# A change to a kernel

A Trainium2 kernel in raw Bass. Each change is traced through the code before it is run; then its result is given, and at the end why.

## The inputs

From the reference program:

~~~python
D_MODEL = 1024
BATCH = 1
SEQ = 1024
DEPTH = 2
CHUNK = 64
N_META = 16
N_A_LAYERS = DEPTH // 2
N_B_LAYERS = DEPTH - N_A_LAYERS
GDN_HEADS = 8
GDN_HEAD_DIM = 128
GDN_WIDTH = GDN_HEADS * GDN_HEAD_DIM
CONV_WIDTH = 4
SB_HEADS = 16
SB_HEAD_DIM = 64
SB_WIDTH = SB_HEADS * SB_HEAD_DIM
SB_BLOCK = 128
D_FF = -(-(8 * D_MODEL) // (3 * 256)) * 256
GDN_IN_COLS = 4 * GDN_WIDTH + 2 * GDN_HEADS
EPS = 1e-6
kernel_name = "yoco_gdn_stickbreaking_hybrid"
_drawn_inputs = setup_inputs
def setup_inputs(seed: int = 0) -> dict:
    key = jax.random.key(seed)
    ks = jax.random.split(key, 20)
    f32 = jnp.float32
    dense = lambda k, shape, fan_in: jax.random.normal(k, shape, f32) * (fan_in ** -0.5)
    gain = lambda k, shape: 1.0 + 0.02 * jax.random.normal(k, shape, f32)
    dt = jnp.exp(jax.random.uniform(ks[5], (N_A_LAYERS, GDN_HEADS), f32, math.log(1e-3), math.log(1e-1)))
    return {
        "x": jax.random.normal(ks[0], (BATCH, SEQ, D_MODEL), f32),
        "meta_tokens": jax.random.normal(ks[1], (N_META, D_MODEL), f32),
        "gdn_norm_g": gain(ks[2], (N_A_LAYERS, D_MODEL)),
        "gdn_w_in": dense(ks[3], (N_A_LAYERS, D_MODEL, GDN_IN_COLS), D_MODEL),
        "gdn_conv_w": dense(ks[4], (N_A_LAYERS, CONV_WIDTH, 3 * GDN_WIDTH), CONV_WIDTH),
        "gdn_a_log": jnp.log(jax.random.uniform(ks[6], (N_A_LAYERS, GDN_HEADS), f32, 1.0, 16.0)),
        "gdn_dt_bias": dt + jnp.log(-jnp.expm1(-dt)),
        "gdn_onorm_g": gain(ks[7], (N_A_LAYERS, GDN_HEAD_DIM)),
        "gdn_w_out": dense(ks[8], (N_A_LAYERS, GDN_WIDTH, D_MODEL), GDN_WIDTH),
        "kv_norm_g": gain(ks[9], (D_MODEL,)),
        "w_kv": dense(ks[10], (D_MODEL, 2 * SB_WIDTH), D_MODEL),
        "sb_norm_g": gain(ks[11], (N_B_LAYERS, D_MODEL)),
        "sb_w_q": dense(ks[12], (N_B_LAYERS, D_MODEL, SB_WIDTH), D_MODEL),
        "sb_w_o": dense(ks[13], (N_B_LAYERS, SB_WIDTH, D_MODEL), SB_WIDTH),
        "ffn_norm_g": gain(ks[14], (DEPTH, D_MODEL)),
        "ffn_w_gate_up": dense(ks[15], (DEPTH, D_MODEL, 2 * D_FF), D_MODEL),
        "ffn_w_down": dense(ks[16], (DEPTH, D_FF, D_MODEL), D_FF),
        "final_norm_g": gain(ks[17], (D_MODEL,)),
    }
def setup_inputs(seed=0):
    import zlib
    import numpy as np
    out = dict(_drawn_inputs(seed))
    spreads = {}
    factors = {'gdn_onorm_g': 4.438,
     'kv_norm_g': 5.395,
     'sb_norm_g': 8.0,
     'ffn_norm_g': 3.021,
     'final_norm_g': 2.872}
    for name, (base, spread) in spreads.items():
        noise = np.random.default_rng([zlib.crc32(name.encode()), seed]).standard_normal(out[name].shape)
        drawn = base * np.exp(spread * noise) if base else spread * noise
        out[name] = __import__('jax').numpy.asarray(drawn.astype(out[name].dtype))
    for name, factor in factors.items():
        out[name] = (out[name] * factor).astype(out[name].dtype)
    return out
~~~

## The kernel

This version passes the check below. Parts that the changes do not touch are left out, as marked.

~~~python
import concourse.bass as bass
from concourse import mybir
from contextlib import ExitStack
F32 = mybir.dt.float32
F32R = mybir.dt.float32r
BF16 = mybir.dt.bfloat16
ALU = mybir.AluOpType
ACT = mybir.ActivationFunctionType
D = 1024
KT = D // 128
SEQ = 1024
META = 16
L = SEQ + META
# ... lines 14 to 16 left out
C = 104
NC = L // C
HG = 4
GW = HG * C
# ... lines 21 to 23 left out
QB = SEQ // 128
PAIRS = 8
# ... lines 26 to 46 left out
SMALL = 16
def level_blocks(b):
    full = C // (2 * b)
# ... lines 50 to 60 stand in the diff
          gdn_w_out, kv_norm_g, w_kv, sb_norm_g, sb_w_q, sb_w_o, ffn_norm_g, ffn_w_gate_up,
          ffn_w_down, final_norm_g, out):
    ds = bass.ds
    s_in = nc.dram_tensor("s_in", (NC, 128, 32 * C), F32).ap()
    s_kv = nc.dram_tensor("s_kv", (16, 128, L), F32).ap()
    s_q = nc.dram_tensor("s_q", (8, 128, SEQ), F32).ap()
# ... lines 67 to 75 left out
    with ctx:
        def sem(name):
            return ctx.enter_context(nc.semaphore(name))
# ... lines 79 to 81 left out
        XH = keep("XH", [128, KT, L], F32R)
        XL = keep("XL", [128, KT, L], F32R)
        ident = keep("ident", [128, 128])
# ... lines 85 to 88 left out
        identb = keep("identb", [128, 128], BF16)
        maskb = keep("maskb", [128, 128], BF16)
# ... lines 91 to 121 left out
        with ExitStack() as a:
# ... lines 123 to 130 left out
            B = [{n: core(f"{n}{g}", s) for n, s in [
                ("sq", [128, 2, GW]), ("rr", [128, 2, GW]), ("EG", [128, GW]),
                ("KQ", [128, 2, GW]), ("dec", [128, GW]), ("Qd", [128, GW]), ("NT", [C, GW]),
                ("attn", [C, GW]), ("LT", [C, LTB, GW]), ("U", [C, GW]), ("T", [C, GW]),
                ("X", [C, GW]), ("V", [C, 512]), ("K", [C, 512]), ("Kd", [C, 512]),
                ("Ke", [C, 512]), ("u", [C, 512]), ("S", [128, 512]),
                ("o", [128, GW]), ("kdx", [C, HG])]} for g in range(2)]
            for b in B:
                b["tg"], b["WT"], b["on"] = b["X"], b["dec"], b["Qd"]
# ... lines 140 to 153 stand in the diff
        raw_in = [sem(f"raw_in{s}") for s in range(6)]
        w_hi = sem("w_hi")
        w_lo = sem("w_lo")
        mm_chunk = sem("mm_chunk")
        taken = sem("taken")
        d_mm = sem("d_mm")
        d_add = sem("d_add")
        sq_r, ss_r, r_r, xn_r, xh_r, xl_r = (sem(n) for n in (
            "sq_r", "ss_r", "r_r", "xn_r", "xh_r", "xl_r"))
        ssln, cin0, c_dt = sem("ssln"), sem("cin0"), sem("c_dt")
        x_in, p_in, cst, cst2, x_tr, x_cpa, x_cpv, p_tr, p_cp = (sem(n) for n in (
            "x_in", "p_in", "cst", "cst2", "x_tr", "x_cpa", "x_cpv", "p_tr", "p_cp"))
        ab_in, ab_h, ab_l, ab_mm, ab_cp, sml = (sem(n) for n in (
            "ab_in", "ab_h", "ab_l", "ab_mm", "ab_cp", "sml"))
        conv = sem("conv")
        ob = sem("ob")
        stored = [sem("stored0"), sem("stored1")]
        silu_g, act_a, act_h, act_l = (sem(n) for n in ("silu_g", "act_a", "act_h", "act_l"))
        o_tr, o_cpa, o_cpv, o_out = sem("o_tr"), sem("o_cpa"), sem("o_cpv"), [sem("o_out0"), sem("o_out1")]
        block = ctx.enter_context(nc.Block())
        NORMS, n0 = {}, 0
        for name, chs, col in (("gdn", ALL_CH, GN), ("f0", ALL_CH, FN), ("kv", ALL_CH, KVN),
                               ("sb", SEQ_NCH, SBN), ("f1", SEQ_NCH, FN + 8), ("fin", SEQ_NCH, FIN)):
            NORMS[name] = (chs, n0, col)
            n0 += len(chs)
        XL0 = {n: NORMS[n][1] for n in NORMS}
# ... lines 180 to 192 stand in the diff
        def slot3(t):
            return t[:, :].rearrange("p (k n) -> p k n", k=KT)
        def ffn_jobs(layer, g, last=False):
            gu, dn = w_gu[layer], w_dn[layer]
            col = g * 256
            return [gu[:, :, ds(FF + col, 128)], gu[:, :, ds(col + 128, 128)],
                    gu[:, :, ds(FF + col + 128, 128)],
                    None if last else gu[:, :, ds(col + 256, 128)], (dn, g * 2), (dn, g * 2 + 1)]
        @block.sync
        def _(sp):
# ... lines 203 to 208 left out
            sp.dma_start(xin[0:META, 8, :], meta_tokens).then_inc(x_in, 16)
# ... lines 210 to 244 left out
            def ffn(ph, layer):
                sp.wait_ge(w_lo, ph.job0)
                sp.dma_start(slot3(raw[0]), w_gu[layer][:, :, 0:128]).then_inc(raw_in[0], 16)
                def group(g, first, last):
                    for i, src in enumerate(ffn_jobs(layer, g, last)):
                        if src is None:
                            continue
                        s = (1 + i - (last and i > 3)) % 6
                        if not (first and s):
                            sp.wait_ge(w_lo, g * 6 + (ph.job0 + 1 + i - (last and i > 3) - 5))
                        dst = raw[s]
                        if isinstance(src, tuple):
                            sp.dma_start(dst[:, :], src[0][ds(src[1], 1)].rearrange("a p n -> p (a n)")).then_inc(raw_in[s], 16)
                        else:
                            sp.dma_start(slot3(dst), src).then_inc(raw_in[s], 16)
                group(0, True, False)
                with sp.Fori(1, FG - 1) as g:
                    group(g, False, False)
                group(FG - 1, False, True)
            plain(P_GO)
            ffn(P_F0, 0)
            plain(P_KV)
            plain(P_Q)
# ... lines 268 to 284 stand in the diff
                sp.wait_ge(o_cpa, t + 1)
                sp.wait_ge(o_cpv, t + 1)
                sp.dma_start(out[0, t * 128:(t + 1) * 128, :], fo[:, t % 2, :]).then_inc(o_out[t % 2], 16)
            for b in range(2):
                sp.wait_ge(o_out[b], 16 * QB // 2)
# ... lines 290 to 292 left out
        def _(pool):
            pool.memset(ones[:, :], 1.0).then_inc(cst, 1)
            pool.memset(ident[:, :], 0.0).then_inc(cst, 1)
# ... lines 296 to 298 left out
            pool.memset(maskb[:, :], NEG).then_inc(cst, 1)
            pool.memset(identb[:, :], 0.0).then_inc(cst, 1)
# ... lines 301 to 343 left out
            with pool.Fori(0, NC) as c:
# ... lines 345 to 353 left out
                for g in range(2):
# ... lines 355 to 357 left out
                    src = Xc[:, 0:16, :].rearrange("p (w h) j -> p w h j", w=2)[:, :, hs, :]
                    pool.tensor_tensor(b["sq"][:, :, :].rearrange("p w (h j) -> p w h j", h=HG), src, src,
                                       ALU.mult).then_inc(cs["sq"][g], 1)
                    pool.wait_ge(cs["gb"][g], c)
                    pool.tensor_tensor(b["tg"][:, :].rearrange("p (h j) -> p h j", h=HG),
                                       tri[:, :].unsqueeze(1).broadcast_to([C, HG, C]),
                                       cur[:, 32 + HG * g:32 + HG * g + HG].unsqueeze(2).broadcast_to([C, HG, C]),
                                       ALU.mult).then_inc(cs["tg"][g], 1)
# ... lines 366 to 377 left out
                for v in range(LEVELS):
                    for g in range(2):
# ... lines 380 to 392 left out
                        if v == 2:
# ... lines 394 to 399 left out
                            pool.tensor_tensor(b["Ke"][:, :].rearrange("p (h d) -> p h d", h=HG), k3,
                                               cur[:, 24 + HG * g:24 + HG * g + HG].unsqueeze(2).broadcast_to([C, HG, 128]),
                                               ALU.mult).then_inc(cs["kde"][g], 1)
                for g in range(2):
# ... lines 404 to 407 left out
                    pool.tensor_tensor(s3, s3, egl.broadcast_to([128, HG, 128]), ALU.mult).then_inc(cs["sm2"][g], 1)
                for g in range(2):
                    b = B[g]
                    pool.wait_ge(cs["oc"][g], c + 1)
                    pool.tensor_tensor(b["sq"][:, 0, :], b["o"][:, :], b["o"][:, :], ALU.mult).then_inc(cs["osq"][g], 1)
            for g in range(2):
                pool.wait_ge(cs["ol"][g], NC)
            with pool.Fori(0, 4) as i:
                for s in range(4):
                    pool.wait_ge(taken, i * 12 + (TAKEN0[P_KV] + 3 * (s + 1)))
                    pool.dma_start(s_kv[ds(i * 4 + s, 1)].rearrange("a p n -> p (a n)"), obuf[:, s % 2, :]).then_inc(stored[s % 2], 16)
            with pool.Fori(0, 2) as i:
                for s in range(4):
                    pool.wait_ge(taken, i * 8 + (TAKEN0[P_Q] + 2 * (s + 1)))
                    pool.dma_start(s_q[ds(i * 4 + s, 1)].rearrange("a p n -> p (a n)"), obuf[:, s % 2, 0:SEQ]).then_inc(stored[s % 2], 16)
            for b in range(2):
                pool.wait_ge(stored[b], 16 * 28)
# ... lines 425 to 430 stand in the diff
                act.wait_ge(raw_in[s], count)
                act.activation(WH[s][:, :], raw[s][:, :], ACT.Copy).then_inc(w_hi, 1)
            def norm(name, h_ready):
                chs, n0, _ = NORMS[name]
                for j, (t0, n) in enumerate(chs):
                    h_ready(act, j)
                    act.wait_ge(ss_r, n0 + j)
                    act.activation(sqb[:, :, 0:n], hT[:, :, t0:t0 + n], ACT.Square).then_inc(sq_r, 1)
                    act.wait_ge(ss_r, n0 + j + 1)
                    if n0 + j >= 2:
                        act.wait_ge(xn_r, n0 + j - 1)
                    r = rs[:, (n0 + j) % 2, 0:n]
                    act.activation(r, PS[:, j, 0:n], ACT.Ln, bias=epsc[:, 0:1], scale=1.0 / D).then_inc(ssln, 1)
                    act.wait_ge(ssln, n0 + j + 1)
                    act.activation(r, r, ACT.Exp, scale=-0.5).then_inc(r_r, 1)
                    act.wait_ge(xn_r, n0 + j + 1)
                    if name != "fin":
                        act.activation(XH[:, :, t0:t0 + n], xnb[:, :, 0:n], ACT.Copy).then_inc(xh_r, 1)
# ... lines 449 to 461 left out
            def in_job(h, s, last):
                b = s % 2
                for ch, (t0, n) in enumerate(ALL_CH):
                    act.wait_ge(mm_chunk, h * 12 + (3 * s + ch + 1))
                    src = PS[:, 3 * b + ch, 0:n]
# ... lines 467 to 491 left out
            act.activation(sm[:, :, 0:8], PS[0:C, 7, 0:8 * NC].rearrange("p (c h) -> p c h", h=8), ACT.Copy).then_inc(sml, 1)
            act.wait_ge(sml, 14)
            act.activation(t80[3][:, :, :], sm[:, :, 0:8], ACT.Exp).then_inc(sml, 1)
            with act.Fori(0, NC) as c:
                for g in range(2):
                    b = B[g]
                    act.wait_ge(cs["ss"][g], c + 1)
                    act.wait_ge(cs["on1"][g], c)
                    act.activation(b["rr"][:, :, :], PS[:, 4 * g:4 * g + 2, 0:GW], ACT.Ln, bias=epsc[:, 0:1]).then_inc(cs["rn"][g], 1)
                    act.wait_ge(cs["rn"][g], c * 2 + 1)
                    act.activation(b["rr"][:, :, :], b["rr"][:, :, :], ACT.Exp, scale=-0.5).then_inc(cs["rn"][g], 1)
                    act.wait_ge(cs["gb"][g], c + 1)
                    act.wait_ge(cs["sm2"][g], c)
                    act.activation(b["EG"][:, :], PS[:, 4 * g + 2, 0:GW], ACT.Exp).then_inc(cs["eg"][g], 1)
                for g in range(2):
                    b = B[g]
                    act.wait_ge(cs["dmm"][g], c + 1)
                    act.activation(b["kdx"][:, :], b["kdx"][:, :], ACT.Exp).then_inc(cs["dec"][g], 1)
                    act.activation(b["dec"][0:C, :], b["dec"][0:C, :], ACT.Exp).then_inc(cs["dec"][g], 1)
# ... lines 511 to 518 stand in the diff
                        act.wait_ge(cs["x"][g], c * (LEVELS - 1) + v + 1)
                        act.activation(b["X"][:, :], PS[0:C, 4 * g + 1, 0:GW], ACT.Copy).then_inc(cs["xc"][g], 1)
                for g in range(2):
                    b = B[g]
                    act.wait_ge(cs["wt"][g], c + 1)
                    act.activation(b["WT"][:, :], PS[:, 4 * g, 0:GW], ACT.Copy).then_inc(cs["wtc"][g], 1)
                for g in range(2):
                    b = B[g]
                    act.wait_ge(cs["op"][g], c + 1)
                    act.activation(b["o"][:, :], PS[:, 4 * g + 2, 0:GW], ACT.Copy).then_inc(cs["oc"][g], 1)
                for g in range(2):
                    b = B[g]
                    act.wait_ge(cs["oss"][g], c + 1)
                    act.activation(b["rr"][:, 0, :], PS[:, 4 * g, 0:GW], ACT.Ln, bias=epsc[:, 0:1], scale=1.0 / GD).then_inc(cs["orn"][g], 1)
                    act.wait_ge(cs["orn"][g], c * 2 + 1)
                    act.activation(b["rr"][:, 0, :], b["rr"][:, 0, :], ACT.Exp, scale=-0.5).then_inc(cs["orn"][g], 1)
                for g in range(2):
                    b = B[g]
                    act.wait_ge(cs["on2"][g], c + 1)
                    act.activation(XH[:, HG * g:HG * g + HG, ds(c * C, C)],
                                   b["on"][:, :].rearrange("p (h j) -> p h j", h=HG), ACT.Copy).then_inc(cs["oh"][g], 1)
# ... lines 540 to 549 left out
            def ffn(ph, layer, name, h_ready):
                nch, chs = ph.nch, ph.chunks
                t00 = chs[0][0]
                W = chs[-1][0] + chs[-1][1] - t00
# ... lines 554 to 592 left out
            def project(ph, name, tiles0):
                act.wait_ge(xl_r, XL0[name] + len(NORMS[name][0]))
                for l in range(ph.jobs):
                    b = l % 2
                    act.wait_ge(stored[b], 16 * ((tiles0 + l) // 2))
                    for ch, (t0, n) in enumerate(ph.chunks):
                        o0 = t0 - ph.chunks[0][0]
                        act.wait_ge(mm_chunk, ph.mm0 + ph.nch * l + ch + 1)
                        act.activation(obuf[:, b, o0:o0 + n], PS[:, ph.nch * b + ch, 0:n], ACT.Copy).then_inc(taken, 1)
# ... lines 602 to 605 left out
            project(P_KV, "kv", 32)
            first_splits(P_Q)
            for b in range(2):
# ... lines 609 to 654 stand in the diff
            ffn(P_F1, 1, "f1", lambda e, j: e.wait_ge(taken, TAKEN0[P_O] + P_O.mm))
            act.wait_ge(d_mm, 24 * FG + 16 * FG)
            norm("fin", lambda e, j: e.wait_ge(d_add, 24 * FG + 16 * (FG - 1) + 8 * (j // 2 + 1)))
            for t in range(QB):
# ... lines 659 to 661 left out
                act.activation(fo[:, t % 2, 0:512], PS[:, 4 + 2 * (t % 2), :], ACT.Copy).then_inc(o_cpa, 1)
        @block.vector
        def _(dve):
            own = {"n": 0}
            def norm(name):
                chs, n0, col = NORMS[name]
                for j, (t0, n) in enumerate(chs):
                    dve.wait_ge(r_r, n0 + j + 1)
                    if name != "fin" and n0 + j:
                        dve.wait_ge(xl_r, n0 + j)
                        dve.wait_ge(xh_r, n0 + j)
                    if name == "fin":
                        for m in range(KT):
                            dst = hT[:, m, t0:t0 + n]
# ... lines 676 to 687 left out
            def lo(s, count):
# ... lines 689 to 749 left out
            with dve.Fori(0, NC) as c:
                dve.wait_ge(c_cur, c + 1)
                dve.wait_ge(c_load, c * 16 + 16)
                for g in range(2):
# ... lines 754 to 760 left out
                    gb = v3(PS[0:C, 4 * g + 2, 0:GW])
                    dve.tensor_tensor(v3(b["dec"][0:C, :]), gb, gj.broadcast_to([C, HG, C]), ALU.subtract)
# ... lines 763 to 806 left out
                    dve.tensor_tensor(b["S"][:, :], PS[:, 4 * g + 3, :], b["S"][:, :], ALU.add).then_inc(cs["snew"][g], 1)
# ... lines 808 to 812 left out
                    dve.tensor_tensor(b["on"][:, :], b["o"][:, :], b["rr"][:, 0, :], ALU.mult).then_inc(cs["on1"][g], 1)
                    dve.wait_ge(cs["on1"][g], c + 1)
                    dve.scalar_tensor_tensor(b["on"][:, :], b["on"][:, :], pvec[:, ON:ON + 1],
                                             Gt[:, HG * g:HG * g + HG, :].rearrange("p h j -> p (h j)"),
                                             ALU.mult, ALU.mult).then_inc(cs["on2"][g], 1)
                for g in range(2):
# ... lines 819 to 821 left out
                    dst = slice(HG * g, HG * g + HG)
                    dve.tensor_tensor(XL[:, dst, ds(c * C, C)], v3(b["on"][:, :]),
                                      XH[:, dst, ds(c * C, C)].bitcast(F32), ALU.subtract).then_inc(cs["ol"][g], 1)
            def add_phase(ph):
                for s in range(4):
                    lo(s, ph.job0 + s + 1)
                for l in range(ph.jobs):
                    for ch, (t0, n) in enumerate(ph.chunks):
                        dve.wait_ge(mm_chunk, ph.mm0 + ph.nch * l + ch + 1)
                        dst = hT[:, l, t0:t0 + n]
# ... lines 832 to 834 left out
            def ffn(ph, layer):
                nch, chs = ph.nch, ph.chunks
                t00 = chs[0][0]
                W = chs[-1][0] + chs[-1][1] - t00
# ... lines 839 to 859 left out
                def body(g, nxt):
# ... lines 861 to 866 left out
                    for u in range(DU):
# ... lines 868 to 872 left out
                        dst = hT[:, m, t0:t0 + n]
                        dve.tensor_tensor(dst, PS[:, banks[u % len(banks)], 0:n], dst, ALU.add).then_inc(d_add, 1)
# ... lines 875 to 882 left out
            for g in range(2):
                dve.wait_ge(cs["ol"][g], NC)
            add_phase(P_GO)
            ffn(P_F0, 0)
            for s in range(4):
                lo(s, P_KV.job0 + s + 1)
            norm("kv")
            for l in range(P_KV.jobs - 4):
                lo(l % 4, P_KV.job0 + l + 5)
            for s in range(4):
                lo(s, P_Q.job0 + s + 1)
            norm("sb")
# ... lines 895 to 929 stand in the diff
            for t in range(QB):
                dve.wait_ge(o_tr, 2 * t + 2)
                if t >= 2:
# ... lines 933 to 935 left out
        def _(pe):
            def norm(name):
                chs, n0, _ = NORMS[name]
                for j, (t0, n) in enumerate(chs):
                    pe.wait_ge(sq_r, n0 + j + 1)
# ... lines 941 to 943 left out
            def chunk(s, bank, t0, n):
                for k in range(KT):
                    wh, wl = WH[s][:, 128 * k:128 * k + 128], WL[s][:, 128 * k:128 * k + 128]
                    xh, xl = XH[:, k, t0:t0 + n], XL[:, k, t0:t0 + n]
# ... lines 948 to 973 left out
            for c in range(NC):
                for k in range(KT):
                    xh, xl = XH[:, k, c * C:(c + 1) * C], XL[:, k, c * C:(c + 1) * C]
# ... lines 977 to 996 left out
            with pe.Fori(0, NC) as c:
# ... lines 998 to 1007 left out
                for g in range(2):
# ... lines 1009 to 1014 left out
                    m.then_inc(cs["kk"][g], 1)
                    pe.wait_ge(cs["dm"][g], c + 1)
                    pe.wait_ge(cs["eg"][g], c + 1)
# ... lines 1018 to 1020 left out
                    for h in range(HG):
                        m = pe.transpose(PS[0:C, p0 + 3, h * 128:(h + 1) * 128], Xc[:, 16 + HG * g + h, :], ident[:, :])
                    m.then_inc(cs["tr"][g], 1)
                for g in range(2):
                    b, p0 = B[g], 4 * g
                    pe.wait_ge(cs["lt"][g], c * LEVELS + 1)
                    pe.wait_ge(cs["nt0"][g], c + 1)
                    for h in range(HG):
                        m = pe.transpose(PS[0:C, p0, h * C:(h + 1) * C], hd(b["LT"][:, 0, :], h), ident[0:C, 0:C])
                    m.then_inc(cs["t1p"][g], 1)
                for v in range(LEVELS - 1):
                    for g in range(2):
                        b, p0 = B[g], 4 * g
                        if v == 0:
                            pe.wait_ge(cs["t1"][g], c + 1)
# ... lines 1036 to 1042 stand in the diff
                        pe.wait_ge(cs["xc"][g], c * (LEVELS - 1) + v)
                        for h in range(HG):
                            m = pe.matmul(PS[0:C, p0 + 1, h * C:(h + 1) * C], hd(b["LT"][:, (v + 1) % LTB, :], h), hd(b["T"], h), start=True, stop=True)
                        m.then_inc(cs["x"][g], 1)
                    for g in range(2):
                        b, p0 = B[g], 4 * g
                        pe.wait_ge(cs["xc"][g], c * (LEVELS - 1) + (v + 1))
                        for h in range(HG):
                            if v < LEVELS - 2:
                                pe.matmul(PS[0:C, p0 + 2, h * C:(h + 1) * C], hd(b["U"], h), hd(b["X"], h), start=True, stop=True)
                        for h in range(HG):
                            m = pe.matmul(PS[0:C, p0 + 3, h * C:(h + 1) * C], hd(b["X"], h), hd(b["U"], h), start=True, stop=True)
                        m.then_inc(cs["tu"][g], 1)
                for g in range(2):
                    b, p0 = B[g], 4 * g
                    pe.wait_ge(cs["u"][g], c * (LEVELS - 1) + (LEVELS - 1))
                    pe.wait_ge(cs["kde"][g], c * 2 + 2)
                    for h in range(HG):
                        m = pe.matmul(PS[:, p0, h * C:(h + 1) * C], hd(b["Ke"], h, 128), hd(b["U"], h), start=True, stop=True)
                    m.then_inc(cs["wt"][g], 1)
# ... lines 1063 to 1100 left out
            def ffn(ph, layer, name):
# ... lines 1102 to 1148 left out
                with pe.Fori(0, FG - 1) as g:
# ... lines 1150 to 1154 left out
            norm("kv")
            dense(P_KV, "kv")
            norm("sb")
# ... lines 1158 to 1220 stand in the diff
            norm("fin")
            for t in range(QB):
# ... lines 1223 to 1228 left out
                for half in range(2):
                    for k in range(4):
                        m = pe.transpose(PS[:, 4 + 2 * (t % 2) + half, 128 * k:128 * k + 128],
                                         hT[:, 4 * half + k, META + 128 * t:META + 128 * t + 128], ident[:, :])
# ... lines 1233 to 1236 left out
def kernel(**inputs):
# ... lines 1238 to 1243 left out
    for name in _INS:
        a = _np.ascontiguousarray(inputs[name])
        arrays[f"in_{name}"] = a
        args.append(nc.dram_tensor(f"in_{name}", a.shape, _mybir.dt.from_np(a.dtype), kind="ExternalInput").ap())
# ... lines 1248 to 1251 left out
~~~

## The check

Each version is built for the chip and then run in the instruction-level simulator with its race detector on. The run must end, and the outputs must be finite and agree with the reference within bounds. A version can fail by a data race, a semaphore race, a deadlock, NaN or inf, wrong values, a read of memory that it has not written, or a refusal by the build. The simulator fills memory that was never written with NaN and refuses most reads of bytes that still belong to an earlier tile.

## Change 1, to the kernel above

~~~diff
--- before.py
+++ after.py
@@ -50,11 +50,23 @@
     rest = C - full * 2 * b
     return ([(0, full, 2 * b)] if full else []) + ([(full * 2 * b, 1, rest)] if rest else [])
 CONSTS = 5 + sum(3 if w > 1 << v else 1 for v in range(LEVELS) for _, _, w in level_blocks(1 << v))
-def tr_groups(i):
-    return [(0, min(4, i + 1))] + ([(4, i - 3)] if i > 3 else []) + [(8, 1)]
-def tr_before(u):
-    return sum(len(tr_groups(v // 2)) for v in range(u))
-TRG = tr_before(2 * QB)
+def pair_groups():
+    gs = [("V", 0, 0, 4, "act"), ("V", 0, 4, 4, "act"), ("V", 0, 8, 1, "act")]
+    for u in range(2 * QB):
+        i = u % QB
+        gs.append(("W", u, 0, min(4, i + 1), "act"))
+        if i > 3:
+            gs.append(("W", u, 4, i - 3, "dve"))
+        gs.append(("W", u, 8, 1, "dve"))
+    return gs + [("O", 0, 0, 3, "act"), ("O", 0, 3, 3, "act"), ("O", 0, 6, 2, "act")]
+GROUPS = pair_groups()
+NGR = len(GROUPS)
+assert NGR % 2 == 0
+def copied(n, engine):
+    return sum(g[4] == engine for g in GROUPS[:n])
+Z0 = (3 * 512, 0)
+def group_numbers(kind, u=0):
+    return [n for n, g in enumerate(GROUPS) if g[0] == kind and g[1] == u]
 def down_banks(nch):
     return list(range(2 * nch, 8)) + list(range(nch, 2 * nch))
 def trunk(nc, x, meta_tokens, gdn_norm_g, gdn_w_in, gdn_conv_w, gdn_a_log, gdn_dt_bias, gdn_onorm_g,
@@ -140,14 +152,20 @@
         with ExitStack() as a:
             def att(name, shape, dt=F32):
                 return a.enter_context(nc.sbuf_tensor(name, shape, dt))
-            kq = [att(f"kq{i}", [128, L + SEQ]) for i in range(2)]
-            vT = [att(f"vT{i}", [128, L]) for i in range(2)]
+            kraw = [att(f"kraw{i}", [128, L]) for i in range(2)]
+            qraw = [att(f"qraw{i}", [128, SEQ]) for i in range(2)]
+            KH = [att(f"KH{i}", [128, L], F32R) for i in range(2)]
+            KL = [att(f"KL{i}", [128, L], F32R) for i in range(2)]
+            QS = [att(f"QS{i}", [128, SEQ], F32R) for i in range(2)]
+            vT = att("vT", [128, L])
             Vt = att("Vt", [128, 9, 128])
             kp = [att(f"kp{i}", [128, L]) for i in range(2)]
             sg = [att(f"sg{i}", [128, L]) for i in range(2)]
             Pr = [att(f"Pr{i}", [128, L + 1]) for i in range(2)]
             wt = [att(f"wt{i}", [128, L]) for i in range(2)]
             wT = [att(f"wT{i}", [128, 9, 128]) for i in range(2)]
+            ot = att("ot", [128, QB, 128])
+            oT = att("oT", [128, SEQ])
         with ExitStack() as a:
             fo = a.enter_context(nc.sbuf_tensor("fo", [128, 2, D], F32))
         PS = ctx.enter_context(nc.psum_tensor("PS", [128, 8, 512], F32))
@@ -180,13 +198,15 @@
         def xn_needed(norm, ph, ch):
             return XL0[norm] + (ch + 1) * (len(NORMS[norm][0]) // ph.nch)
         cs = {}
-        for n in ("sq tg ss gb rn eg kn dm qd dmm dec kk tr att nt0 vt kt kde nt lt u1 t1p t1 x xc tu t u "
+        for n in ("sq tg ss gb rn eg kn dm qd dmm dec kk tr att nt0 kt kde nt lt u1 t1p t1 x xc tu u "
                   "wt wtc up us op sp sm2 snew oc osq oss orn on1 on2 oh ol").split():
             cs[n] = [sem(f"c_{n}{g}") for g in range(2)]
         c_load, c_gate, c_cur, c_s0 = sem("c_load"), sem("c_gate"), sem("c_cur"), sem("c_s0")
         t_load = [sem("t_load0"), sem("t_load1")]
-        t_vt, t_vc, t_z, t_kp, t_sg, t_p, t_w, t_tr, t_tc, t_o, t_oh, t_ol, t_one = (
-            sem(f"t_{n}") for n in "vt vc z kp sg p w tr tc o oh ol one".split())
+        (t_vload, t_hi, t_lo, t_z, t_kp, t_sg, t_p, t_w, t_tr, t_ca, t_cd, t_pv, t_o, t_oh, t_ol, t_one) = (
+            sem(f"t_{n}") for n in "vload hi lo z kp sg p w tr ca cd pv o oh ol one".split())
+        def free(eng, s, n):
+            eng.wait_ge(s, n + 1)
         def weights_of(ph, j, layer=0):
             w = {P_GO: w_go, P_KV: w_kvv, P_Q: w_q, P_O: w_o}[ph]
             return w[:, :, ds(j * 128, 128)]
@@ -268,17 +288,24 @@
             sp.wait_ge(mm_chunk, P_O.mm0)
             for b in range(2):
                 sp.wait_ge(stored[b], 16 * 28)
-            def pair(j, b):
-                sp.dma_start(kq[b][:, 0:L], s_kv[ds(j, 1)].rearrange("a p n -> p (a n)")).then_inc(t_load[b], 16)
-                sp.dma_start(kq[b][:, L:L + SEQ], s_q[ds(j, 1)].rearrange("a p n -> p (a n)")).then_inc(t_load[b], 16)
-                sp.dma_start(vT[b][:, :], s_kv[ds(j + 8, 1)].rearrange("a p n -> p (a n)")).then_inc(t_load[b], 16)
-            pair(0, 0)
-            pair(1, 1)
-            with sp.Fori(0, PAIRS // 2 - 1) as i:
-                for b in range(2):
-                    sp.wait_ge(t_z, i * 32 + 16 * (b + 1))
-                    pair(i * 2 + 2 + b, b)
-            sp.wait_ge(t_ol, QB * PAIRS)
+            def load_head(j, b):
+                for half in range(2):
+                    rows = slice(64 * half, 64 * half + 64)
+                    sp.dma_start(kraw[b][rows, :], s_kv[ds(j, 1), 64 * b:64 * b + 64].rearrange("a p n -> p (a n)")).then_inc(t_load[b], 16)
+                    sp.dma_start(qraw[b][rows, :], s_q[ds(j, 1), 64 * b:64 * b + 64].rearrange("a p n -> p (a n)")).then_inc(t_load[b], 16)
+            def load_v(j):
+                sp.dma_start(vT[:, :], s_kv[ds(j + 8, 1)].rearrange("a p n -> p (a n)")).then_inc(t_vload, 16)
+            load_head(0, 0)
+            load_v(0)
+            load_head(0, 1)
+            with sp.Fori(0, PAIRS - 1) as i:
+                sp.wait_ge(t_lo, i * 4 + 2)
+                load_head(i + 1, 0)
+                sp.wait_ge(t_tr, i * NGR + 3)
+                load_v(i + 1)
+                sp.wait_ge(t_lo, i * 4 + 4)
+                load_head(i + 1, 1)
+            free(sp, t_ol, PAIRS)
             plain(P_O)
             ffn(P_F1, 1)
             for t in range(QB):
@@ -425,6 +452,32 @@
             pool.wait_ge(mm_chunk, P_O.mm0)
             for b in range(2):
                 pool.memset(Pr[b][:, L:L + 1], 1.0).then_inc(t_one, 1)
+            def split_head(j, b, n_z):
+                pool.wait_ge(t_load[b], j * 64 + 64)
+                if n_z is not None:
+                    pool.wait_ge(t_z, n_z)
+                pool.wait_ge(t_one, 2)
+                pool.tensor_copy(KH[b][:, :], kraw[b][:, :]).then_inc(t_hi, 1)
+                pool.tensor_copy(QS[b][:, :], qraw[b][:, :]).then_inc(t_hi, 1)
+                pool.wait_ge(t_hi, j * 4 + (2 * b + 2))
+                pool.tensor_tensor(KL[b][:, :], kraw[b][:, :], KH[b][:, :].bitcast(F32), ALU.subtract).then_inc(t_lo, 1)
+                pool.wait_ge(t_lo, j * 4 + (2 * b + 1))
+                pool.tensor_tensor(QS[b][64:128, :], qraw[b][64:128, :], QS[b][64:128, :].bitcast(F32),
+                                   ALU.subtract).then_inc(t_lo, 1)
+            def result(j):
+                xh, xl = (X[:, ds(j, 1), META:L].rearrange("p a n -> p (a n)") for X in (XH, XL))
+                free(pool, t_ca, (j + 1) * copied(NGR, "act"))
+                pool.tensor_copy(xh, oT[:, :]).then_inc(t_oh, 1)
+                pool.wait_ge(t_oh, j + 1)
+                pool.tensor_tensor(xl, oT[:, :], xh.bitcast(F32), ALU.subtract).then_inc(t_ol, 1)
+            pool.sem_inc(t_ol, 1)
+            split_head(0, 0, None)
+            split_head(0, 1, None)
+            with pool.Fori(0, PAIRS - 1) as i:
+                split_head(i + 1, 0, i * 16 + 8)
+                split_head(i + 1, 1, i * 16 + 16)
+                result(i)
+            result(PAIRS - 1)
         @block.scalar
         def _(act):
             def hi(s, count):
@@ -511,8 +564,8 @@
                 for g in range(2):
                     b = B[g]
                     act.wait_ge(cs["tr"][g], c + 1)
-                    act.activation(b["K"][:, :], PS[0:C, 4 * g + 2, :], ACT.Copy).then_inc(cs["kt"][g], 1)
-                    act.activation(b["V"][:, :], PS[0:C, 4 * g + 3, :], ACT.Copy).then_inc(cs["vt"][g], 1)
+                    act.activation(b["K"][:, :], PS[0:C, 4 * g + 2, :], ACT.Copy)
+                    act.activation(b["V"][:, :], PS[0:C, 4 * g + 3, :], ACT.Copy).then_inc(cs["kt"][g], 1)
                 for v in range(LEVELS - 1):
                     for g in range(2):
                         b = B[g]
@@ -609,46 +662,52 @@
                 act.wait_ge(stored[b], 16 * 24)
             norm("sb", lambda e, j: None)
             project(P_Q, "sb", 48)
-            def attention_pair(i2, b):
-                for j, (n0, nb) in enumerate(((0, 4), (4, 4), (8, 1))):
-                    act.wait_ge(t_vt, i2 * 6 + (3 * b + j + 1))
-                    rows = META if j == 2 else 128
-                    act.activation(Vt[0:rows, n0:n0 + nb, :], PS[0:rows, 6, 0:128 * nb].rearrange("p (k n) -> p k n", n=128),
-                                   ACT.Copy).then_inc(t_vc, 1)
-                def sigmoids(u):
-                    i, par = u // 2, u % 2
-                    n = META + 128 * (i + 1)
-                    z = PSf[:, 1536 * par + 496:1536 * par + 496 + n]
-                    act.wait_ge(t_z, i2 * 32 + (16 * b + u + 1))
-                    if u >= 2:
-                        act.wait_ge(t_p, i2 * 32 + (16 * b + u - 1))
-                    else:
-                        act.wait_ge(t_p, i2 * 32 + 16 * b)
-                    act.activation(kp[par][:, 0:n], z, ACT.Sigmoid, scale=-0.125).then_inc(t_kp, 1)
-                    act.wait_ge(t_w, i2 * 32 + (16 * b + max(u - 1, 0)))
-                    act.activation(sg[par][:, 0:n], z, ACT.Sigmoid, scale=0.125).then_inc(t_sg, 1)
-                sigmoids(0)
+            PSf = PS[:, :, :].rearrange("p b n -> p (b n)")
+            def sigmoids(j, u):
+                i, b = u % QB, u % 2
+                n = META + 128 * (i + 1)
+                z = PSf[:, Z0[b]:Z0[b] + n]
+                act.wait_ge(t_z, j * 16 + (u + 1))
+                free(act, t_p, j * 16 + max(u - 1, 0))
+                act.activation(kp[b][:, 0:n], z, ACT.Sigmoid, scale=-0.125).then_inc(t_kp, 1)
+                free(act, t_w, j * 16 + max(u - 1, 0))
+                act.activation(sg[b][:, 0:n], z, ACT.Sigmoid, scale=0.125).then_inc(t_sg, 1)
+            def copy_group(j, n):
+                kind, u, k0, nb, _ = GROUPS[n]
+                src = PS[:, 5 + n % 2, 0:128 * nb].rearrange("p (k n) -> p k n", n=128)
+                rows = META if k0 == 8 else 128
+                act.wait_ge(t_tr, j * NGR + (n + 1))
+                if kind == "O":
+                    free(act, t_ol, j)
+                    act.activation(oT[:, 128 * k0:128 * (k0 + nb)], PS[:, 5 + n % 2, 0:128 * nb], ACT.Copy).then_inc(t_ca, 1)
+                    return
+                if kind == "W":
+                    free(act, t_pv, j * 16 + max(u - 1, 0))
+                dst = Vt if kind == "V" else wT[u % 2]
+                act.activation(dst[0:rows, k0:k0 + nb, :], src[0:rows], ACT.Copy).then_inc(t_ca, 1)
+            def pair(j, last):
+                for n in group_numbers("V"):
+                    copy_group(j, n)
                 for u in range(2 * QB):
-                    i, par = u // 2, u % 2
-                    if u + 1 < 2 * QB:
-                        sigmoids(u + 1)
-                    for j, (k0, nb) in enumerate(tr_groups(i)):
-                        act.wait_ge(t_tr, i2 * (2 * TRG) + (TRG * b + tr_before(u) + j + 1))
-                        rows = META if k0 == 8 else 128
-                        if j == 0 and u >= 2:
-                            act.wait_ge(t_o, i2 * 32 + (16 * b + u - 1))
-                        act.activation(wT[par][0:rows, k0:k0 + nb, :],
-                                       PS[0:rows, 6, 0:128 * nb].rearrange("p (k n) -> p k n", n=128),
-                                       ACT.Copy).then_inc(t_tc, 1)
-                    if par:
-                        act.wait_ge(t_o, i2 * 32 + (16 * b + u + 1))
-                        act.activation(XH[:, ds(i2 * 2 + b, 1), META + 128 * i:META + 128 * (i + 1)].rearrange("p a n -> p (a n)"),
-                                       PS[:, 7, 0:128], ACT.Copy).then_inc(t_oh, 1)
-            PSf = PS[:, :, :].rearrange("p b n -> p (b n)")
-            with act.Fori(0, PAIRS // 2) as i2:
-                for b in range(2):
-                    attention_pair(i2, b)
-            act.wait_ge(t_ol, QB * PAIRS)
+                    if not (last and u == 2 * QB - 1):
+                        sigmoids(j, u + 1)
+                    for n in group_numbers("W", u):
+                        if GROUPS[n][4] == "act":
+                            copy_group(j, n)
+                    if u == QB:
+                        head_out(j, 0)
+                head_out(j, 1)
+                for n in group_numbers("O"):
+                    copy_group(j, n)
+            def head_out(j, b):
+                free(act, t_pv, j * 16 + (8 * b + 8))
+                act.activation(ot[:, :, 64 * b:64 * b + 64], PS[:, 7, :].rearrange("p (i d) -> p i d", d=64), ACT.Copy).then_inc(t_o, 1)
+            act.sem_inc(t_ca, 1)
+            sigmoids(0, 0)
+            with act.Fori(0, PAIRS - 1) as j:
+                pair(j, False)
+            pair(PAIRS - 1, True)
+            free(act, t_ol, PAIRS)
             first_splits(P_O)
             for l in range(P_O.jobs):
                 next_split(P_O, l)
@@ -895,35 +954,33 @@
             for l in range(P_Q.jobs - 4):
                 lo(l % 4, P_Q.job0 + l + 5)
             dve.wait_ge(t_one, 2)
-            def attention_pair(i2, b):
+            dve.sem_inc(t_p, 1)
+            dve.sem_inc(t_w, 1)
+            def copy_groups(j, u):
+                for n in group_numbers("W", u):
+                    _, _, k0, nb, engine = GROUPS[n]
+                    if engine != "dve":
+                        continue
+                    rows = META if k0 == 8 else 128
+                    dve.wait_ge(t_tr, j * NGR + (n + 1))
+                    free(dve, t_pv, j * 16 + max(u - 1, 0))
+                    dve.tensor_copy(wT[u % 2][0:rows, k0:k0 + nb, :],
+                                    PS[0:rows, 5 + n % 2, 0:128 * nb].rearrange("p (k n) -> p k n", n=128)).then_inc(t_cd, 1)
+            with dve.Fori(0, PAIRS) as j:
                 for u in range(2 * QB):
-                    i, par = u // 2, u % 2
+                    i, b = u % QB, u % 2
                     n = META + 128 * (i + 1)
-                    k = i2 * 32 + (16 * b + u)
-                    dve.wait_ge(t_kp, k + 1)
-                    Pv = Pr[par][:, L - n:L]
-                    dve.wait_ge(t_w, k)
-                    dve.tensor_tensor_scan(Pv[:, ::-1], kp[par][:, 0:n][:, ::-1], kp[par][:, 0:n][:, ::-1], 1.0,
+                    dve.wait_ge(t_kp, j * 16 + (u + 1))
+                    free(dve, t_w, j * 16 + u)
+                    dve.tensor_tensor_scan(Pr[b][:, L - n:L][:, ::-1], kp[b][:, 0:n][:, ::-1], kp[b][:, 0:n][:, ::-1], 1.0,
                                            ALU.mult, ALU.bypass).then_inc(t_p, 1)
-                    dve.wait_ge(t_p, k + 1)
-                    dve.wait_ge(t_sg, k + 1)
-                    if u >= 2:
-                        dve.wait_ge(t_tr, i2 * (2 * TRG) + (TRG * b + tr_before(u - 1)))
-                    else:
-                        dve.wait_ge(t_tr, i2 * (2 * TRG) + TRG * b)
-                    dve.tensor_tensor(wt[par][:, 0:n], Pr[par][:, L - n + 1:L + 1], sg[par][:, 0:n], ALU.mult).then_inc(t_w, 1)
-                    if u >= 2 and par == 0:
-                        finish(i2, b, i - 1)
-                finish(i2, b, QB - 1)
-            def finish(i2, b, i):
-                dve.wait_ge(t_oh, i2 * 16 + (8 * b + i + 1))
-                cols = slice(META + 128 * i, META + 128 * (i + 1))
-                dve.tensor_tensor(XL[:, ds(i2 * 2 + b, 1), cols].rearrange("p a n -> p (a n)"), PS[:, 7, 0:128],
-                                  XH[:, ds(i2 * 2 + b, 1), cols].rearrange("p a n -> p (a n)").bitcast(F32),
-                                  ALU.subtract).then_inc(t_ol, 1)
-            with dve.Fori(0, PAIRS // 2) as i2:
-                for b in range(2):
-                    attention_pair(i2, b)
+                    if u:
+                        copy_groups(j, u - 1)
+                    free(dve, t_p, j * 16 + (u + 1))
+                    dve.wait_ge(t_sg, j * 16 + (u + 1))
+                    dve.wait_ge(t_tr, j * NGR + (group_numbers("W", u - 2)[-1] + 1 if u >= 2 else 1))
+                    dve.tensor_tensor(wt[b][:, 0:n], Pr[b][:, L - n + 1:L + 1], sg[b][:, 0:n], ALU.mult).then_inc(t_w, 1)
+                copy_groups(j, 2 * QB - 1)
             add_phase(P_O)
             ffn(P_F1, 1)
             norm("fin")
@@ -1036,7 +1093,6 @@
                             pe.wait_ge(cs["u1"][g], c + 1)
                             pe.wait_ge(cs["att"][g], c + 1)
                             pe.wait_ge(cs["kt"][g], c + 1)
-                            pe.wait_ge(cs["vt"][g], c + 1)
                         else:
                             pe.wait_ge(cs["u"][g], c * (LEVELS - 1) + v)
                         pe.wait_ge(cs["lt"][g], c * LEVELS + (v + 2))
@@ -1158,63 +1214,79 @@
             dense(P_Q, "sb")
             PSf = PS[:, :, :].rearrange("p b n -> p (b n)")
             pe.wait_ge(taken, TAKEN0[P_O])
-            def attention_pair(i2, b):
-                K, Q = kq[b][:, 0:L], kq[b][:, L:L + SEQ]
-                pe.wait_ge(t_load[b], i2 * 48 + 48)
-                pe.wait_ge(t_ol, i2 * 16 + 8 * b)
-                for j, blocks in enumerate((range(0, 4), range(4, 8), (8,))):
-                    pe.wait_ge(t_vc, i2 * 6 + (3 * b + j))
-                    if j == 0:
-                        pe.wait_ge(t_tc, i2 * (2 * TRG) + TRG * b)
-                    for k in blocks:
-                        n, t0 = (META, 0) if k == 8 else (128, META + 128 * k)
-                        m = pe.transpose(PS[0:n, 6, 128 * (k % 4):128 * (k % 4) + 128], vT[b][:, t0:t0 + n], ident[:, :])
-                    m.then_inc(t_vt, 1)
-                def scores(u):
-                    i, par = u // 2, u % 2
-                    rows = slice(64 * par, 64 * par + 64)
-                    q = Q[rows, 128 * i:128 * i + 128]
-                    z0 = 1536 * par + 496
-                    pe.wait_ge(t_sg, i2 * 32 + (16 * b + max(u - 1, 0)))
-                    pe.matmul(PSf[:, z0:z0 + META], q, K[rows, 0:META], start=True, stop=True)
-                    for k0 in range(0, i + 1, 4):
-                        nb = min(4, i + 1 - k0)
-                        last = k0 + nb == i + 1
-                        m = pe.matmul(PSf[:, z0 + META + 128 * k0:z0 + META + 128 * (k0 + nb)], q,
-                                      K[rows, META + 128 * k0:META + 128 * (k0 + nb)], start=True, stop=not last)
-                    d = z0 + META + 128 * i
-                    pe.matmul(PSf[:, d:d + 128], identb[:, :], maskb[:, :], start=False, stop=True).then_inc(t_z, 1)
-                scores(0)
-                scores(1)
+            def scores(j, u):
+                h, i, b = u // QB % 2, u % QB, u % 2
+                n, q = META + 128 * (i + 1), QS[h][:, 128 * i:128 * i + 128]
+                if i == 0:
+                    pe.wait_ge(t_lo, j * 4 + (2 * (u // QB) + 2))
+                if u >= 2:
+                    pe.wait_ge(t_sg, j * 16 + (u - 1))
+                for c0 in range(0, n, 512):
+                    c1 = min(c0 + 512, n)
+                    m0 = max(c0, n - 128)
+                    z = PSf[:, Z0[b] + c0:Z0[b] + c1]
+                    pe.matmul(z, q, KL[h][:, c0:c1], start=True, stop=False)
+                    m = pe.matmul(z, q, KH[h][:, c0:c1], start=False, stop=m0 >= c1)
+                    if m0 < c1:
+                        m = pe.matmul(PSf[:, Z0[b] + m0:Z0[b] + c1], identb[:, :], maskb[:, m0 - n + 128:c1 - n + 128],
+                                      start=False, stop=True)
+                m.then_inc(t_z, 1)
+            def group(j, n):
+                kind, u, k0, nb, _ = GROUPS[n]
+                if n < 2:
+                    free(pe, t_ca, j * copied(NGR, "act"))
+                elif GROUPS[n - 2][4] == "act":
+                    free(pe, t_ca, j * copied(NGR, "act") + copied(n - 1, "act"))
+                else:
+                    pe.wait_ge(t_cd, j * copied(NGR, "dve") + copied(n - 1, "dve"))
+                for k in range(k0, k0 + nb):
+                    r0, rn = (0, META) if k == 8 else (META + 128 * k, 128)
+                    src = {"V": vT[:, r0:r0 + rn], "W": wt[u % 2][:, r0:r0 + rn], "O": ot[:, min(k, 7), :]}[kind]
+                    if kind == "O":
+                        rn = 128
+                    m = pe.transpose(PS[0:rn, 5 + n % 2, 128 * (k - k0):128 * (k - k0) + 128], src, ident[:, :])
+                m.then_inc(t_tr, 1)
+            def weigh(j, u):
+                i, h = u % QB, u // QB
+                gs = group_numbers("W", u)
+                for n in gs:
+                    _, _, k0, nb, engine = GROUPS[n]
+                    if engine == "act":
+                        free(pe, t_ca, j * copied(NGR, "act") + copied(n + 1, "act"))
+                    else:
+                        pe.wait_ge(t_cd, j * copied(NGR, "dve") + copied(n + 1, "dve"))
+                    if u == QB and n == gs[0]:
+                        pe.wait_ge(t_o, j * 2 + 1)
+                    for k in range(k0, k0 + nb):
+                        rn = META if k == 8 else 128
+                        m = pe.matmul(PS[:, 7, 64 * i:64 * i + 64], wT[u % 2][0:rn, k, :], Vt[0:rn, k, 64 * h:64 * h + 64],
+                                      start=(k == 0), stop=(n == gs[-1]))
+                m.then_inc(t_pv, 1)
+            def pair(j, last):
+                pe.wait_ge(t_vload, j * 16 + 16)
+                for n in group_numbers("V"):
+                    group(j, n)
                 for u in range(2 * QB):
-                    i, par = u // 2, u % 2
-                    pe.wait_ge(t_w, i2 * 32 + (16 * b + u + 1))
-                    done = 0
-                    gs = tr_groups(i)
-                    for j, (k0, nb) in enumerate(gs):
-                        pe.wait_ge(t_tc, i2 * (2 * TRG) + (TRG * b + tr_before(u) + j))
-                        if j == 0 and u == 0:
-                            pe.wait_ge(t_vc, i2 * 6 + (3 * b + 3))
-                        for k in range(k0, k0 + nb):
-                            n, t0 = (META, 0) if k == 8 else (128, META + 128 * k)
-                            m = pe.transpose(PS[0:n, 6, 128 * (k - k0):128 * (k - k0) + 128], wt[par][:, t0:t0 + n], ident[:, :])
-                        m.then_inc(t_tr, 1)
-                        if j == 0 and u + 2 < 2 * QB:
-                            scores(u + 2)
-                    if u >= 2 and par == 0:
-                        pe.wait_ge(t_ol, i2 * 16 + (8 * b + i))
-                    rows = slice(64 * par, 64 * par + 64)
-                    for j, (k0, nb) in enumerate(gs):
-                        pe.wait_ge(t_tc, i2 * (2 * TRG) + (TRG * b + tr_before(u) + j + 1))
-                        for k in range(k0, k0 + nb):
-                            n = META if k == 8 else 128
-                            m = pe.matmul(PS[rows, 7, 0:128], Vt[0:n, k, rows], wT[par][0:n, k, :],
-                                          start=(j == 0 and k == k0), stop=(j == len(gs) - 1 and k == k0 + nb - 1))
-                    m.then_inc(t_o, 1)
-            with pe.Fori(0, PAIRS // 2) as i2:
-                for b in range(2):
-                    attention_pair(i2, b)
-            pe.wait_ge(t_ol, QB * PAIRS)
+                    pe.wait_ge(t_w, j * 16 + (u + 2))
+                    ns = group_numbers("W", u)
+                    group(j, ns[0])
+                    if not (last and u + 2 >= 2 * QB):
+                        scores(j, u + 2)
+                    for n in ns[1:]:
+                        group(j, n)
+                    if u:
+                        weigh(j, u - 1)
+                weigh(j, 2 * QB - 1)
+                pe.wait_ge(t_o, j * 2 + 2)
+                for n in group_numbers("O"):
+                    group(j, n)
+            pe.sem_inc(t_pv, 1)
+            scores(0, 0)
+            scores(0, 1)
+            with pe.Fori(0, PAIRS - 1) as j:
+                pair(j, False)
+            pair(PAIRS - 1, True)
+            free(pe, t_ol, PAIRS)
             dense(P_O, None)
             norm("f1")
             ffn(P_F1, 1, "f1")
~~~

### Trace

1. The hunks, in order.
- Helpers: `GROUPS` lists transpose groups V, W, O with a copy engine; `Z0 = (1536, 0)`.
- SBUF: `kraw`, `qraw`, float32r `KH`, `KL`, `QS`, single `vT`, `ot`, `oT`.
- Semaphores: `c_vt`, `c_t` dropped; new `t_*` names; `free` waits for n+1.
- SP: per-head loads onto both partition halves; V load on `t_vload`.
- Pool: `split_head`, `result`, one `sem_inc(t_ol)`.
- ACT: the K copy loses its increment; the V copy increments `kt`.
- ACT attention: sigmoids, copies from banks 5/6, `head_out` from bank 7.
- DVE: scan, copies to `wT`, multiply to `wt`.
- PE: `vt` wait removed; `scores`, `group`, `weigh`.

2. Counts. V has 3 groups. W has 2 groups for i = 0..3 and 3 for i = 4..7, 20 per head, 40 per pair. O has 3. NGR = 46, even. ACT copies 3 + 16 + 3 = 22, DVE 24. W u=0 is n = 3, 4; u=15 is n = 40..42; O is 43..45.

3. Banks of z. n runs 144, 272, 400, 528, 656, 784, 912, 1040 for i = 0..7, and b = u % 2 = i % 2. Even i starts at 1536 and reaches at most 2448, banks 3 and 4. Odd i starts at 0 and reaches 1040, banks 0..2. Transposes use 5 and 6, the output 7. Chunks start at multiples of 512, one bank each. For n = 528 the mask splits: columns 400:512 take `maskb[:, 0:112]`, columns 512:528 take `112:128`. Nothing overlaps.

4. Semaphore count. `cs` loses two names, 4 semaphores; the `t_` list grows from 13 to 16. Net minus one. Whether `cs["t"]` or `cs["vt"]` is still named in the lines left out cannot be seen.

5. SBUF, per partition. Before: 16512 + 8320 + 4608 + 8320 + 8320 + 8328 + 8320 + 9216 = 71944 bytes. After: `kraw` 8320, `qraw` 8192, `KH` 8320, `KL` 8320, `QS` 8192, `vT` 4160, `ot` and `oT` 8192, the unchanged six 47112: 100808. The kept tensors are partly left out, so the total cannot be formed.

6. The `kt` merge. PE's wait on `kt` now follows only the V copy. The Trainium skill, page PSUM — Partial Sum Buffer, states that the ScalarE queue is strict FIFO and that an attached increment fires at completion; it does not say in words that the earlier K copy has finished then. The count stays one per chunk. Other waiters are in left-out lines. A small open risk.

7. Pool. `t_load[b]` gets 4 × 16 = 64 per head, and the next four loads wait on `t_lo` i·4+2 or +4, after both reads of `kraw` and `qraw`. `KH[0]` for j=1 is rewritten after `t_z` ≥ 8, scores u=0..7 done; `KH[1]` after 16. PE's scores(0,16) waits `t_lo` ≥ 6, given by split_head(1,0), which needs only `t_z` 8. scores(1,8) waits 8, split_head(1,1). No PSUM operand on Pool. `result(0)` waits `t_ca` ≥ 23, seed plus 22 copies. The arithmetic is (qh+ql)·(kl+kh) over the two halves. The cross-core warning does not bite: each read is on the partitions written, behind a wait.

8. ACT sigmoids against DVE. `t_p` and `t_w` carry seed 1, so value k+2 means step k done. sigmoids(0,2) overwrites `kp[0]` after `t_p` ≥ 2, scan 0: closed. sigmoids(0,16) waits `t_p` ≥ 16, scan 14, the last reader of `kp[0]`. sigmoids(j,17) is not issued; pair(j+1) issues u=1 with `t_z` ≥ 18, matching scores(j,17). `sg` follows `t_w` likewise.

9. PE scores overwrite z after `t_sg` ≥ u−1, the sigmoid of u−2. For u = 0, 1 of pair 0 banks 3 and 0 are covered by `taken`.

10. Banks 5/6. Group n waits for the copy of n−2: copied(n−1) counts through index n−2. For n = 0, 1 it waits `t_ca` ≥ 22j+1, all earlier O copies; earlier DVE copies were awaited in weigh(15). Copies n and n+1 sit on different banks; copy n+2 follows transpose n+2, which follows copy n. ACT and DVE are never in one bank at the same time.

11. `wT[u%2]` is rewritten after `t_pv` ≥ u, weigh(u−2) done with seed 1. `Vt` for pair j+1 is written after transposes that follow weigh(j,15), and ACT has already passed `t_pv` in head_out(j,1). `wt[b]` at u ≥ 2 waits for the last group of u−2; at u = 0, 1 it waits `t_tr` ≥ 46j+1.

12. Bank 7. Head 0 writes columns 64i for i = 0..7. weigh(8) waits `t_o` ≥ 2j+1; head_out(j,0) waits `t_pv` ≥ 16j+9, weigh(7), which PE issues in trip u=8. ACT reaches it after copy of W8's first group, transposed in the same trip. Closed without a cycle. Next pair's weigh(0) follows `t_o` ≥ 2j+2. Each `start=(k == 0)` clears bits after the earlier columns are finished; their data stays.

13. Deadlock in the steady trip? PE trip u: group ns[0], scores(u+2), groups ns[1:], weigh(u−1). ns[0] needs a copy from W(u−1). Where W(u−1) has three groups that copy is DVE's, made in trip u before the multiply u, needing `t_pv` ≥ u−1, weigh(u−3), issued in PE trip u−2; where it has two, it is ACT's. For i > 3, ns[2] waits ACT's copy of ns[0], behind sigmoids(u+1), which needs `t_w` ≥ u+1, multiply u−1: done. scores(u+2) needs sigmoid u: done. At the end DVE's copy_groups(15) needs weigh(13). At the pair boundary ACT copies V after O of the previous pair; O copies wait `t_ol` ≥ j+1, result(j−1), which Pool reaches after `t_z` ≥ 16j. No cycle.

14. Seeds and semaphore ordering. `t_ca`, `t_p`, `t_w`, `t_pv`, `t_ol` each get a bare `sem_inc` before later attached increments on the same engine. Is a wait met by two different increments? `t_ol`: seed on Pool, then `result`, far later through waits. `t_ca`, `t_p`, `t_w`, `t_pv`: no earlier engine instruction in flight increments them, and the seed is issued before the first incrementer is dispatched. Waits for value 1 guard nothing. How the simulator treats `sem_inc` the Trainium skill does not say.

15. Cross-phase reuse. `ot` for pair j+1 is written by head_out(j+1,0) after ACT waited on `t_tr` for O groups. `oT` waits `t_ol`. Pool writes `XH`, `XL` after `mm_chunk` ≥ `P_O.mm0`. Pool writes `KH`, `QS`, which may alias `obuf`, after `t_load`, itself behind SP's `stored` waits. `vT` reload waits `t_tr` ≥ 46i+3.

16. Pool's neighbours: `KH` and `QS` copies both increment `t_hi`; the wait is for both. `KL` rewrite is under the same `t_z` wait. `QS[64:128]` in place follows `t_hi`.

17. Weighing. No count disagrees and no cycle appears. Remaining risks are the build (29 KB more SBUF, float32r written by Pool, mixing with the bf16 mask matmul), and the unsignalled K copy. The riskiest new access is ACT's read of bank 7, closed by `pe.wait_ge(t_o, j * 2 + 1)`. The forecast is a pass.

Verdict before the run: it passes the check (chance of passing: 57 in 100).

### Result

The version failed with a data race.

~~~text
RaceCondition: Serialization hazard (Pool instruction with Q7 core 0 reading SBUF partitions 64-79 then Pool instruction with Q7 core 4 reading SBUF partitions 64-79): the earlier instruction is Pool instruction #429 and engine Pool is only synchronized with Pool instructions through #428 when the current instruction issues; two Q7 cores both reading, or both writing, the same 16 SBUF partitions at the same time can corrupt data and hang the Pool engine (seen on trn2 hardware). Make the Pool engine wait for the earlier instruction's completion before it issues the current one.
Earlier instruction:
I-826 :  PL TensorTensor wait:S[t_lo]>=1 out=[dt.float32r@QS0_set+65536:[[1024, 64], [1, 1024]]] in=[dt.float32@qraw0_set+65536:[[1024, 64], [1, 1024]], dt.float32@QS0_set+65536:[[1024, 64], [1, 1024]]] op=AluOpType.subtract  update:S[t_lo]++1
Current instruction:
I-829 :  PL TensorCopy wait:S[t_one]>=2 out=[dt.float32r@KH1_set:[[1040, 128], [1, 1040]]] in=[dt.float32@kraw1_set:[[1040, 128], [1, 1040]]]  update:S[t_hi]++1
~~~

## Trying a fix

The earlier instruction is #429, the in-place subtract on `QS[b][64:128, :]` in `split_head(0, 0)`, which the change added. Pool counts Q7 cores from the operand's start partition, so core 0 reads partitions 64-79 there. The current instruction, the full-height copy of `kraw[1]` to `KH[1]` in `split_head(0, 1)`, gives those partitions to core 4. Its printed waits, `t_load`, `t_one` and for `b` = 0 later `t_z`, do not cover the subtract; the last wait on `t_lo` reached only `KL`, instruction #428. The repair here makes Pool wait for the subtract's own increment, `j * 4 + (2 * b + 2)`, before any next Pool instruction. Placed at the end of `split_head`, the wait also covers the loop's second `split_head` and `result(i)`, which follow the same half-height subtract.

~~~diff
--- before.py
+++ after.py
@@ -465,4 +465,5 @@
                 pool.tensor_tensor(QS[b][64:128, :], qraw[b][64:128, :], QS[b][64:128, :].bitcast(F32),
                                    ALU.subtract).then_inc(t_lo, 1)
+                pool.wait_ge(t_lo, j * 4 + (2 * b + 2))
             def result(j):
                 xh, xl = (X[:, ds(j, 1), META:L].rearrange("p a n -> p (a n)") for X in (XH, XL))
~~~

Each call makes two increments of `t_lo`, so the count after it is exactly 4j + 2b + 2, and the new wait is met by Pool's own subtract. Entry to the subtract is already guarded by the wait for `KL`. No count, buffer or other engine's order changes, so no cycle can arise. The other printed Pool operands in this phase start at partition 0. The remaining risk is a later fault that this early stop hid, in the transposes, seeds or values; a pass is likely. Chance of passing: 83 in 100.

The patched version passed the check.

The run confirms that the wait closes the reported hazard and that the check finds no second fault behind it; the patched version was not run on a chip. It cures the fault and gives up only the overlap of the half-height subtract with Pool's next instruction. One phrase is wrong: "for `b` = 0 later `t_z`". Inside the loop both calls of `split_head` wait on `t_z`, and neither wait covers the subtract.

## Why change 1 failed

The deciding rule comes from the message: two Q7 cores must not both read, or both write, the same 16 partitions at once, even in different tensors. The Trainium skill, page GPSIMD Engine Reference, agrees that consecutive Pool instructions are no barrier between cores. Before the change no printed Pool compute instruction of the attention phase started past partition 0, so each partition kept its core. The message reports corruption and hangs on trn2.

The trace in hindsight. Step 7 closed the question with "The cross-core warning does not bite: each read is on the partitions written, behind a wait." It assumed that a partition keeps the same core in every instruction and that only a read after a write on the same bytes matters. It did not treat `QS[b][64:128, :]`, a Pool operand starting at partition 64, as a case apart.

Step 16, on Pool's neighbours, looked only backwards: "`QS[64:128]` in place follows `t_hi`." Looking forwards, Pool's next wait on `t_lo` is for 3, and it stands after the copies to `KH[1]` and `QS[1]` and the subtract to `KL[1]`; for `t_lo` ≥ 2 only SP and PE wait.

Step 17 therefore named bank 7 as the riskiest access and forecast a pass. The recounts of steps 2 to 5 hold (NGR 46; 71944 and 100808 bytes). The patched version leaves the unsignalled K copy of step 6 as it is, and passes in the simulator.

To carry over. When a change adds a Pool compute instruction whose operands start at another partition than those of its neighbours, find the earlier and later Pool instructions that give any of the same partitions to another Q7 core. Between each such pair in which both read, or both write, those partitions, Pool must have a wait or an explicit drain that covers the completion of the earlier one. Two reads, or two writes, count even when they touch different tensors.
